# A change to a kernel

A Trainium2 kernel in raw Bass. Each change is traced through the code before it is run; then its result is given, and at the end why.

## The inputs

From the reference program:

~~~python
D_MODEL = 1024
BATCH = 1
SEQ = 256
DEPTH = 2
CTX_LEN = 256
GRID_W = 64
D_MIX = D_MODEL
DIFF_HEADS = 4
DIFF_HEAD_DIM = 32
DIFF_V_DIM = 2 * DIFF_HEAD_DIM
DIFF_WIDTH = DIFF_HEADS * DIFF_V_DIM
HGRN_HEADS = 4
HGRN_K = 128
HGRN_V = 128
HGRN_WIDTH = HGRN_HEADS * HGRN_V
HGRN_CHUNK = 32
SWA_Q_HEADS = 4
SWA_KV_HEADS = 2
SWA_GROUP = SWA_Q_HEADS // SWA_KV_HEADS
SWA_HEAD_DIM = 64
SWA_WIDTH = SWA_Q_HEADS * SWA_HEAD_DIM
WINDOW = 128
Q_BLOCK = 128
D_FF = 2816
N_EXPERTS = 8
TOP_K = 2
ROPE_BASE = 10000.0
NORM_EPS = 1e-6
IN_SIZES = (DIFF_WIDTH,) * 3 + (HGRN_WIDTH,) * 5 + (SWA_WIDTH, SWA_KV_HEADS * SWA_HEAD_DIM, SWA_KV_HEADS * SWA_HEAD_DIM)
D_IN = sum(IN_SIZES)
N_DENSE = (DEPTH + 1) // 2
N_MOE = DEPTH // 2
F32 = jnp.float32
kernel_name = 'hymba_style_diffusion_hybrid_trunk'
_drawn_inputs = setup_inputs
def setup_inputs(seed: int = 0) -> dict:
    key = jax.random.key(seed)
    ks = jax.random.split(key, 24)
    nrm = lambda k, shape, s: jax.random.normal(k, shape, F32) * s
    gain = lambda k, shape: 1.0 + 0.02 * jax.random.normal(k, shape, F32)
    return {
        'x': nrm(ks[0], (BATCH, SEQ, D_MODEL), 1.0),
        'c': nrm(ks[1], (BATCH, D_MODEL), 1.0),
        'ctx': nrm(ks[2], (BATCH, CTX_LEN, D_MODEL), 1.0),
        'c_ctx': nrm(ks[3], (D_MODEL,), 1.0),
        'ada_w': nrm(ks[4], (DEPTH, D_MODEL, 6 * D_MODEL), 0.5 * D_MODEL ** -0.5),
        'ada_b': nrm(ks[5], (DEPTH, 6 * D_MODEL), 0.02),
        'norm_mix_g': gain(ks[6], (DEPTH, D_MODEL)),
        'norm_ffn_g': gain(ks[7], (DEPTH, D_MODEL)),
        'w_in': nrm(ks[8], (DEPTH, D_MODEL, D_IN), D_MODEL ** -0.5),
        'w_out': nrm(ks[9], (DEPTH, D_MIX, D_MODEL), D_MIX ** -0.5),
        'diff_qk_norm_g': gain(ks[10], (DEPTH, 2, DIFF_HEAD_DIM)),
        'diff_lambda': nrm(ks[11], (DEPTH, 4, DIFF_HEAD_DIM), 0.1),
        'diff_subln_g': gain(ks[12], (DEPTH, DIFF_V_DIM)),
        'hgrn_lb_logits': nrm(ks[13], (2, DEPTH, HGRN_WIDTH), 0.5),
        'hgrn_norm_g': gain(ks[14], (DEPTH, HGRN_V)),
        'swa_qk_norm_g': gain(ks[15], (DEPTH, 2, SWA_HEAD_DIM)),
        'swa_sink': nrm(ks[16], (DEPTH, SWA_Q_HEADS), 0.5),
        'ffn_w1': nrm(ks[17], (N_DENSE, D_MODEL, D_FF), D_MODEL ** -0.5),
        'ffn_w3': nrm(ks[18], (N_DENSE, D_MODEL, D_FF), D_MODEL ** -0.5),
        'ffn_w2': nrm(ks[19], (N_DENSE, D_FF, D_MODEL), D_FF ** -0.5),
        'moe_router': nrm(ks[20], (N_MOE, D_MODEL, N_EXPERTS), D_MODEL ** -0.5),
        'moe_w1': nrm(ks[21], (N_MOE, N_EXPERTS, D_MODEL, D_FF), D_MODEL ** -0.5),
        'moe_w3': nrm(ks[22], (N_MOE, N_EXPERTS, D_MODEL, D_FF), D_MODEL ** -0.5),
        'moe_w2': nrm(ks[23], (N_MOE, N_EXPERTS, D_FF, D_MODEL), D_FF ** -0.5),
    }
def setup_inputs(seed=0):
    import zlib
    import numpy as np
    out = dict(_drawn_inputs(seed))
    spreads = {}
    factors = {'norm_mix_g': 6.389,
     'norm_ffn_g': 3.872,
     'diff_qk_norm_g': 8.0,
     'diff_lambda': 2.712,
     'diff_subln_g': 50.52,
     'hgrn_lb_logits': 8.0,
     'hgrn_norm_g': 6.904,
     'swa_qk_norm_g': 8.0,
     'swa_sink': 8.0}
    for name, (base, spread) in spreads.items():
        noise = np.random.default_rng([zlib.crc32(name.encode()), seed]).standard_normal(out[name].shape)
        drawn = base * np.exp(spread * noise) if base else spread * noise
        out[name] = jnp.asarray(drawn.astype(out[name].dtype))
    for name, factor in factors.items():
        out[name] = (out[name] * factor).astype(out[name].dtype)
    return out
~~~

## The kernel

This version passes the check below. Parts that the changes do not touch are left out, as marked.

~~~python
from contextlib import ExitStack
import math
import numpy as np
import concourse.bass as bass
import concourse.mybir as mybir
F32 = mybir.dt.float32
U8 = mybir.dt.uint8
BF16 = mybir.dt.bfloat16
I32 = mybir.dt.int32
ALU = mybir.AluOpType
ACT = mybir.ActivationFunctionType
AX = mybir.AxisListType
P = 128
D = 1024
KC = D // P
NT = 4
# ... lines 17 to 19 left out
D_FF = 2816
FC = D_FF // P
# ... lines 22 to 25 left out
NH = 4
C_AQK, C_AV, C_BQ, C_BI, C_BFF, C_BFB, C_BG, C_C = 0, 512, 768, 1280, 1792, 2304, 2816, 3328
LEVELS = [1, 2, 4, 8, 16, 32, 64]
FT = [(0, 512), (512, 512), (1024, 512), (1536, 512), (2048, 512), (2560, 256)]
# ... lines 30 to 32 left out
K_AT = {k: sum(K_WIDTH[j] for j in range(k)) for k in K_WIDTH}
# ... lines 34 to 82 left out
def trunk(nc, t):
    ctx = ExitStack()
    with ctx:
# ... lines 86 to 88 left out
        def S(name):
            if name not in sems:
                sems[name] = ctx.enter_context(nc.semaphore(name))
            return sems[name]
        X = sb("X", [P, NT, D])
# ... lines 94 to 114 left out
        STAT = sb("STAT", [P, 3, 96])
        PS = ctx.enter_context(nc.psum_tensor("PS", [P, 8, 512], F32))
        def B(i):
            return PS[:, i, :]
# ... lines 119 to 121 left out
        def A(at, *shape):
            n = int(np.prod(shape))
            a = int(at * 256)
            v = ARENA[:, a:a + n]
            names = "abcde"[:len(shape)]
            if len(shape) == 1:
                return v
            return v.rearrange(f"p ({' '.join(names)}) -> p {' '.join(names)}", **dict(zip(names[1:], shape[1:])))
# ... lines 130 to 144 left out
        XN = A(24, NT, D)
        HT = A(0, KC, 512)
        TMP = A(108, NT, 512)
        TMP2 = A(116, NT, 512)
        QKT = A(108, 4, 512)
        CT = A(116, 3, 512)
        AST = A(122, 6, 32, 2)
        EX = A(24, 4, 2, 512)
# ... lines 153 to 158 stand in the diff
        YT = A(24, 2, 512)
        ADAB = [A(124, 512), A(101, 512)]
        MROW = [A(126, 512), A(103, 512)]
        def parts(at, kib, *shape):
            v = ARENA[:, 256 * at:256 * (at + kib)].bitcast(BF16).rearrange(
                "p (h a b) -> p h a b", h=2, b=shape[-1])
            return v[:, 0], v[:, 1]
        ACTH, ACTL = parts(16, 44, FC, 512)
        HTH, HTL = parts(113, 16, KC, 512)
        MTH, MTL = parts(0, 16, KC, 512)
        WSPLIT = [parts(61 + 16 * i, 16, KC, 512) for i in range(2)]
        HSPLIT = [parts(145 + 8 * i, 8, KC // 2, 512) for i in range(2)]
        UT = A(93, 4, 512)
        FTMP = A(61, 8, 512)
        in_layer0 = {
# ... lines 174 to 178 left out
            "o_added": 2 * NT, "out_mm": 2 * NT}
# ... lines 180 to 183 left out
        for step in ("s", "mx", "nb", "exp", "r", "ratio", "p", "pt", "at", "pv", "o"):
            in_layer0["a_" + step] = 2 * NH * NT
        def since(L, name):
            return L * in_layer0[name]
# ... lines 188 to 195 left out
        def rows_of(v):
            return v.rearrange("p k n -> p (k n)").rearrange("p (c n) -> p c n", n=D)
        def item(key, place, pieces, used, split=False, part=lambda v: v):
            loads[place] += 16 * len(pieces)
            it = dict(place=place, full=loads[place], raw=part(RAW_AT[place]),
                      place_free=sorted({free[b] for b in BLOCKS[place] if b in free}),
                      loads=[(ada_view(RAW_AT[place]) if where == "ada" else
# ... lines 203 to 207 left out
            if split:
                kind = "H" if place[0] == "H" else "W"
                users = slot_users[kind]
                hi, lo = (HSPLIT if kind == "H" else WSPLIT)[len(users) % 2]
                it["number"] = len(slot_users["H"]) + len(slot_users["W"]) + 1
                it["hi"], it["lo"] = part(hi), part(lo)
# ... lines 214 to 228 left out
                    ("bi", "N", C_BI, 512, "act"), ("bg", "N", C_BG, 512, "act")):
                for u in (lat if key == "bg" else range(4)):
                    out.append((key, u, kind, c0, w, eng))
            return out
        def ada_view(v):
            return v.rearrange("p k n -> p (k n)").rearrange("p (k n) -> p k n", n=2048)
        def ada_item(L, j, place):
# ... lines 236 to 250 stand in the diff
                    ada_item(0, j, ("R0", "R1", "E0", "E1")[j])
            units = proj_units(L)
            for g, key in enumerate(dict.fromkeys(u[0] for u in units)):
                c0, w = next((u[3], u[4]) for u in units if u[0] == key)
                last = max(i for i, u in enumerate(units) if u[0] == key)
                if key == "c":
                    pieces = [(slice(64 * n, 64 * n + 64), cols(t["w_in"][L], C_C + 64 * h, 64))
                              for n, h in enumerate((0, 2, 1, 3))]
                    pieces.append((slice(256, 512), cols(t["w_in"][L], C_C + 256, 256)))
                else:
                    pieces = [(slice(0, w), cols(t["w_in"][L], c0, w))]
                item((key, L), f"R{g % 2}", pieces, ("proj_mm", since(L, "proj_mm") + last + 1))
                if L == 0:
                    for j in {1: (4, 5, 6, 7), 2: (8, 9), 3: (10, 11)}.get(g, ()):
                        ada_item(0, j, ("E2", "E1")[j % 2])
            n_out = NT if L == 0 else 2
            for h in range(2):
                for half in range(2):
                    item(("out", L, h, half), f"H{half}",
                         [(slice(0, 512), cols(t["w_out"][L], 512 * h, 512)[:, 4 * half:4 * half + 4, :])],
                         ("out_half", 2 * L + h + 1) if half == 0 else ("out_mm", since(L, "out_mm") + n_out * (h + 1)),
                         split=True)
            if L == 0:
                for key in FFN_LOADS:
                    n = key[-1]
                    place = {"w1": "R0", "w3": "R0", "ada": "R1", "w2": f"R{n % 2}"}[key[0]]
                    if key[0] == "ada":
                        ada_item(1, n, place)
                    elif key[0] == "w2":
                        rows = min(4 * P, D_FF - 4 * P * n)
                        src = t["ffn_w2"][0][4 * P * n:4 * P * n + rows, :].rearrange("(c p) n -> p c n", p=P)
                        item(key, place, [(None, src)], ("ffn_y_mm", n + 1), split=True,
                             part=lambda v, r=rows // P: v[:, 0:2 * r, :])
                    else:
                        f0, w = FT[n]
                        item(key, place, [(slice(0, w), cols(t["ffn_" + key[0]][0], f0, w))],
                             ("ffn_u_mm" if key[0] == "w1" else "ffn_v_mm", 4 * n + w // P),
# ... lines 288 to 292 left out
        def act_split(act, key):
# ... lines 294 to 296 left out
            act.activation(it["hi"], raw, ACT.Copy).then_inc(S("split_hi"), 1)
        def dve_split(dve, key):
            it = items[key]
            dve.wait_ge(S("split_hi"), it["number"])
            dve.tensor_tensor(it["lo"], it["raw"], it["hi"], ALU.subtract).then_inc(S("split_lo"), 1)
        def pe_parts(pe, key):
            it = items[key]
            pe.wait_ge(S("split_lo"), it["number"])
            return it["hi"], it["lo"]
        def gate(L, which, r):
            return GATE[:, which, r, :] if L == 0 else GATE[:, 0, 1 - which, :]
        ENG = ("pe", "act", "dve", "pool")
        stage_count = {e: 0 for e in ENG}
        def stage_end(eng, me):
            eng.drain().then_inc(S(f"{me}_stage_done"), 1)
            stage_count[me] += 1
            for other in ENG:
                if other != me:
                    eng.wait_ge(S(f"{other}_stage_done"), stage_count[me])
# ... lines 316 to 321 left out
        def ada_steps(L, i):
            turned = [("turned", 0, 0)]
            if i == 0:
                return turned
            return turned + [("gate", 2 * (i - 1) + half, r) for half in range(2) for r in rng(L)]
# ... lines 327 to 329 left out
        for L in range(DEPTH):
# ... lines 331 to 335 left out
        def pe_ada_mm(pe, L, j):
            i, kk = divmod(j, 4)
            w = ada_view(raw_full(pe, ("ada", L, j)))
            ps = B(ADA_ACC)
            if kk == 0:
                if 3 * L + i >= 1:
                    pe.wait_ge(S("ada_row"), 3 * L + i)
                if (L, i) in ((0, 2), (1, 0)):
                    pe.wait_ge(S("ada_cp"), ada_first[L, i])
            for n in range(2):
                for g in range(4):
                    mm = pe.matmul(ps[32 * g:32 * g + 32, :], SC[:, 2 * kk + n, :], w[:, n, 512 * g:512 * g + 512],
                                   start=kk == 0 and n == 0, stop=False)
            if kk == 3:
                if i == 0:
                    pe.wait_ge(S("adab_loaded"), 16 * (L + 1))
                for g in range(4):
                    at = K_AT[K_E12] + 2 * (4 * i + g)
                    mm = pe.matmul(ps[32 * g:32 * g + 2, :], K[0:12, at:at + 2], ADAB[L][0:12, :], start=False, stop=True)
            mm.then_inc(S("ada_mm"), 1)
        def act_ada_row(act, L, i):
            act.wait_ge(S("ada_mm"), 12 * L + 4 * i + 4)
            if 3 * L + i >= 1:
                act.wait_ge(S("ada_spread"), ada_first[L, i])
            act.activation(MROW[L], B(ADA_ACC), ACT.Copy).then_inc(S("ada_row"), 1)
        def pe_ada_spread(pe, L, i, step):
            kind, g, r = ada_steps(L, i)[step]
            n, b = ada_first[L, i] + step, ada_bank(L, i)
            if step == 0:
                pe.wait_ge(S("ada_row"), 3 * L + i + 1)
            if n >= 1:
                pe.wait_ge(S("ada_cp"), n)
            if kind == "turned":
                for c in range(4):
                    mm = pe.matmul(B(b)[:, 8 * c:8 * c + 8], MROW[L][:, P * c:P * c + P], kc(K_SEL8), start=True, stop=True)
            else:
                rows = slice(32 * g, 32 * g + 2)
                sel = K[rows, K_AT[K_SELT] + P * r:K_AT[K_SELT] + P * r + P]
                mm = pe.matmul(B(b), sel, MROW[L][rows, :], start=True, stop=True)
            mm.then_inc(S("ada_spread"), 1)
        def dve_ada_cp(dve, L, i, step):
            kind, g, r = ada_steps(L, i)[step]
            b = ada_bank(L, i)
            dve.wait_ge(S("ada_spread"), ada_first[L, i] + step + 1)
            if kind == "gate":
                half = g % 2
                dve.tensor_copy(gate(L, i - 1, r)[:, 512 * half:512 * half + 512], B(b)).then_inc(S("ada_cp"), 1)
                return
            src = B(b)[:, 0:32].rearrange("p (c m h r) -> p m h c r", c=4, m=2, h=2)
            for m in {0: (0, 1), 1: (3,), 2: (4,)}[i]:
                ins = dve.tensor_copy(MT[:, L, m, :, :].rearrange("p (h c) r -> p h c r", h=2), src[:, m % 2])
            ins.then_inc(S("ada_cp"), 1)
        def dve_ada_gain(dve, L, m):
            g = {1: GMIX, 4: GFFN}[m]
            dve.wait_ge(S("ada_cp"), ada_first[L, 0 if m == 1 else 2] + 1)
            dve.scalar_tensor_tensor(out=MT[:, L, m, :, :], in0=MT[:, L, m, :, :], scalar=1.0, in1=bc(g[:, L, :], 2, 2),
# ... lines 392 to 407 stand in the diff
            if v == 1:
                act_split(act, SPLIT_ITEMS[0])
            for k in range(1, KC, 2):
                act.wait_ge(S(n + "tp"), KC * v + k + 1)
                for r in sorted({x // 2 for x in tt}):
# ... lines 413 to 420 stand in the diff
                pool.wait_ge(S("filled"), 2)
            pool.tensor_scalar(STAT[:, 1, a:b], STAT[:, 0, a:b], 1.0 / D, EPS, ALU.mult, ALU.add).then_inc(S(n + "ms"), 1)
            pool.wait_ge(S(n + "ms"), v + 1)
            pool.tensor_tensor(STAT[:, 2, a:b], STAT[:, 1, a:b], NEGH[:, 0:b - a], ALU.pow).then_inc(S(n + "rstd"), 1)
        def dve_norm(dve, L, which):
            n, tt, v = "norm_", norm_tiles(L, which), 2 * L + which
# ... lines 427 to 429 left out
            for x in tt:
                dve.tensor_scalar(XN[:, x, :], X[:, x, :], STAT[:, 2, x:x + 1], None, ALU.mult).then_inc(S(n + "xn"), 1)
            if v == 0:
                dve_ada_cp(dve, 0, 0, 0)
                dve_ada_gain(dve, 0, 1)
                dve.wait_ge(S("ada_gained"), 1)
            if v == 1:
                dve_split(dve, SPLIT_ITEMS[0])
            for k in range(0, KC, 2):
                dve.wait_ge(S(n + "tp"), KC * v + k + 1)
                for r in sorted({x // 2 for x in tt}):
                    dve.tensor_scalar(HT[:, k, 256 * r:256 * r + 256], B(k % 4)[:, 256 * r:256 * r + 256],
                                      MT[:, L, 3 * which + 1, k, r:r + 1], MT[:, L, 3 * which, k, r:r + 1],
                                      ALU.mult, ALU.add).then_inc(S(n + "ht_dve"), 1)
        def pe_norm(pe, L, which):
            n, tt, v = "norm_", norm_tiles(L, which), 2 * L + which
            nr = len({x // 2 for x in tt})
            pe.wait_ge(S(n + "xn"), 4 * v + len(tt))
            for k in range(KC):
                if v == 0 and k == 4:
                    pe_ada_spread(pe, 0, 0, 0)
                if k >= 4:
                    pe.wait_ge(S(n + ("ht_act" if k % 2 else "ht_dve")), 8 * v + nr * ((k - 4) // 2 + 1))
                for x in tt:
# ... lines 454 to 457 left out
        def proj_places(L):
            seen = {"act": 0, "dve": 0}
            for n, (key, u, kind, c0, w, eng) in enumerate(proj_units(L)):
# ... lines 461 to 467 left out
        for i, at in ((1, (6, 6, 6, 7, 7)), (2, (16, 16, 17, 17, 18))):
            for step in range(5):
                ADA_IN_PROJ.setdefault(at[step], []).append(("spread", i, step))
        def proj_part(L, key, u, w):
            late = L == DEPTH - 1 and (key == "bq" or key in ("aqk", "c") and u in CTX_TILES)
            return slice(256, 512) if late else slice(0, 512 if key in ("bff", "bfb", "bq") else w)
# ... lines 474 to 507 left out
        def act_proj_one(act, L, n):
            key, u, kind, w, eng, bank, i = list(proj_places(L))[n]
            act.wait_ge(S("proj_mm"), since(L, "proj_mm") + n + 1)
            if key == "bq":
                part = proj_part(L, key, u, w)
                act.activation(Q[:, u, part], B(bank)[:, part], ACT.Silu).then_inc(S("proj_act"), 1)
            elif key in ("bi", "bg"):
                act.activation((V if key == "bi" else G)[:, u, :], B(bank), ACT.Copy).then_inc(S("proj_act"), 1)
# ... lines 516 to 549 left out
        def dve_qk(dve, L):
# ... lines 551 to 557 left out
            dve.tensor_reduce(STAT[:, 0, 0:64], TMP.rearrange("p a (g d) -> p (a g) d", d=32), AX.X, ALU.add).then_inc(S(n + "ss"), 1)
            dve.tensor_reduce(STAT[:, 0, 64:88].rearrange("p (a g) -> p a g", g=6),
                              TMP2[:, :, 0:384].rearrange("p a (g d) -> p a g d", d=64), AX.X, ALU.add).then_inc(S(n + "ss"), 1)
            dve.wait_ge(S(n + "rstd"), since(L, n + "rstd") + 2)
            dve.tensor_tensor(a3, a3, bc(STAT[:, 2, 0:64], 2, 32), ALU.mult).then_inc(S(n + "x"), 1)
            for x in range(NT):
                v = CQKV[:, x, 0:384].rearrange("p (g d) -> p g d", d=64)
                dve.tensor_tensor(v, v, bc(STAT[:, 2, 64 + 6 * x:70 + 6 * x], 2, 64), ALU.mult).then_inc(S(n + "x"), 1)
# ... lines 566 to 574 left out
        def pool_qk(pool, L):
            n = "qk_"
            pool.wait_ge(S(n + "ss"), since(L, n + "ss") + 2)
            pool.tensor_scalar(STAT[:, 1, 0:64], STAT[:, 0, 0:64], 1.0 / 32, EPS, ALU.mult, ALU.add).then_inc(S(n + "ms"), 1)
            pool.tensor_scalar(STAT[:, 1, 64:88], STAT[:, 0, 64:88], 1.0 / 64, EPS, ALU.mult, ALU.add).then_inc(S(n + "ms"), 1)
            pool.wait_ge(S(n + "ms"), since(L, n + "ms") + 2)
            pool.tensor_tensor(STAT[:, 2, 0:64], STAT[:, 1, 0:64], NEGH[:, :], ALU.pow).then_inc(S(n + "rstd"), 1)
            pool.tensor_tensor(STAT[:, 2, 64:88], STAT[:, 1, 64:88], NEGH[:, 0:24], ALU.pow).then_inc(S(n + "rstd"), 1)
            pool.wait_ge(S(n + "gained"), since(L, n + "gained") + 4)
            for x in LAT_TILES:
                for src, dim, g, kcos, ksin in ((AQK[:, x, :], 32, 16, K_C32, K_S32),
# ... lines 586 to 601 left out
                    pool.tensor_tensor(src, TMP[:, x, 0:w], TMP2[:, x, 0:w], ALU.add).then_inc(S(n + "rotated"), 1)
# ... lines 603 to 693 left out
        def pool_levels(pool, L):
# ... lines 695 to 746 left out
        def act_states(act, L):
            n = "s_"
            rows, nt = out_rows(L)
            act.activation(G[:, rows, :], G[:, rows, :], ACT.Silu).then_inc(S(n + "g"), 1)
            for i in range(3):
                for d in range(2):
# ... lines 753 to 755 left out
                    act.activation(KDT[:, d, :, :], B(4 * (i % 2) + d).rearrange("p (h k) -> p h k", k=P),
                                   ACT.Copy).then_inc(S(n + "kd"), 1)
            for j in range(nt):
                act.wait_ge(S(n + "o"), since(L, n + "o") + j + 1)
                for h in range(NH):
                    act.activation(SQJ[:, j, P * h:P * h + P], B(j)[:, P * h:P * h + P], ACT.Square,
                                   accum_out=STAT[:, 0, 48 + NH * j + h:49 + NH * j + h]).then_inc(S(n + "sq"), 1)
        def dve_states(dve, L):
# ... lines 764 to 766 left out
            for i in range(3):
                for d in range(2):
# ... lines 769 to 772 left out
                    for h in range(NH):
# ... lines 774 to 776 left out
                        else:
                            total = TB[d][:, NT * h + x:NT * h + x + 1]
                            dve.scalar_tensor_tensor(out=SST[:, i, d, h, :], in0=SST[:, i - 1, d, h, :], scalar=total,
                                                     in1=ps, op0=ALU.mult, op1=ALU.add).then_inc(S(n + "st"), 1)
# ... lines 781 to 787 left out
        def pool_states(pool, L):
            nt = out_rows(L)[1]
            for n, dim, a, ready in (("dp_", 64, 0, L + 1), ("s_", 128, 48, since(L, "s_sq") + NH * nt)):
                pool.wait_ge(S("dp_ss" if n == "dp_" else "s_sq"), ready)
                b = a + NH * nt
                pool.tensor_scalar(STAT[:, 1, a:b], STAT[:, 0, a:b], 1.0 / dim, EPS, ALU.mult, ALU.add).then_inc(S(n + "ms"), 1)
                pool.wait_ge(S(n + "ms"), L + 1)
                pool.tensor_tensor(STAT[:, 2, a:b], STAT[:, 1, a:b], NEGH[:, 0:b - a], ALU.pow).then_inc(S(n + "rstd"), 1)
# ... lines 796 to 798 left out
        def dve_post(dve, L, step):
# ... lines 800 to 804 left out
            elif step == 1:
                dve.wait_ge(S(n + "sq"), L + 1)
                dve.tensor_reduce(STAT[:, 0, 0:NH * nt].rearrange("p (a g) -> p a g", g=NH),
                                  sq.rearrange("p a (g d) -> p a g d", d=64), AX.X, ALU.add).then_inc(S(n + "ss"), 1)
# ... lines 809 to 812 left out
            elif step == 4:
                dve.wait_ge(S(n + "rstd"), L + 1)
                for j, x in enumerate(tiles(L)):
                    mv = MIXAC[:, x, 0:256].rearrange("p (g d) -> p g d", d=64)
                    dve.tensor_tensor(mv, mv, bc(STAT[:, 2, NH * j:NH * j + NH], 2, 64), ALU.mult).then_inc(S(n + "x"), 1)
# ... lines 818 to 837 left out
        def act_qkt(act, L):
            for b in range(0, 7, 2):
                act.wait_ge(S("t_tp"), since(L, "t_tp") + b + 1)
                act.activation(QKT[:, b, :] if b < 4 else CT[:, b - 4, :], B(b), ACT.Copy).then_inc(S("t_act"), 1)
# ... lines 842 to 848 left out
        def pe_att(pe, L):
# ... lines 850 to 854 left out
            for s in range(len(us) + 3):
# ... lines 856 to 877 left out
                if 2 <= s < len(us) + 2:
                    u = s - 2
                    pe.wait_ge(S(n + "p"), since(L, n + "p") + u + 1)
                    if u >= 1:
                        pe.wait_ge(S(n + "at"), since(L, n + "at") + u)
# ... lines 883 to 885 left out
                if s >= 3:
                    u = s - 3
                    kind, h, x = us[u]
                    pe.wait_ge(S(n + "at"), since(L, n + "at") + u + 1)
# ... lines 890 to 896 left out
        def act_att(act, L):
            n, us = "a_", units(L)
            act_proj_one(act, L, FIRST)
            for s in range(len(us) + 3):
                if s < len(us):
# ... lines 902 to 906 left out
                    if kind == "D":
                        for m in range(2):
                            ins = act.activation(EX[:, s % 4, m, 0:nk], B(2 * (s % 2) + m)[:, 0:nk], ACT.Exp,
                                                 bias=AST[:, 1, s, m:m + 1], scale=32 ** -0.5,
                                                 accum_out=AST[:, 2, s, m:m + 1])
# ... lines 912 to 919 left out
                if 2 <= s < len(us) + 2:
# ... lines 921 to 925 left out
                    act.activation(AT[:, u % 2, 0:nk], B(4)[:, 0:nk], ACT.Copy).then_inc(S(n + "at"), 1)
            act_proj_one(act, L, len(proj_units(L)) - 1)
        def dve_att(dve, L):
            n, us = "a_", units(L)
            for s in range(len(us) + 4):
# ... lines 931 to 937 left out
                if s < len(us):
# ... lines 939 to 947 left out
                    else:
                        dve.tensor_reduce(AST[:, 0, s, 0:1], B(2 * (s % 2))[:, 0:nk], AX.X, ALU.max).then_inc(S(n + "mx"), 1)
# ... lines 950 to 952 left out
                if 1 <= s <= len(us):
# ... lines 954 to 957 left out
                    if kind == "D":
# ... lines 959 to 964 left out
                        dve.scalar_tensor_tensor(out=e, in0=EX[:, u % 4, 1, 0:nk], scalar=AST[:, 5, u, 0:1], in1=e,
                                                 op0=ALU.mult, op1=ALU.add).then_inc(S(n + "p"), 1)
                    else:
                        dve.tensor_tensor(AST[:, 5, u, 0:1], AST[:, 2, u, 0:1], AST[:, 3, u, 0:1], ALU.add).then_inc(S(n + "ratio"), 1)
# ... lines 969 to 977 left out
        def pe_out(pe, L):
# ... lines 979 to 986 left out
            for h in range(2):
                for half in range(2):
                    hi, lo = pe_parts(pe, ("out", L, h, half))
                    for i, x in enumerate(ts):
                        for j in range(KC // 2):
                            k = 4 * half + j
                            for m, (a, b) in enumerate(((MTH, hi), (MTH, lo), (MTL, hi))):
# ... lines 994 to 999 left out
        def act_out(act, L):
            n, a = "o_", P * tiles(L)[0]
            for half in range(2):
                act_split(act, ("out", L, 0, half))
            for k in range(KC):
                act.wait_ge(S(n + "tp"), KC * L + k + 1)
# ... lines 1006 to 1011 stand in the diff
            for half in range(2):
                dve_split(dve, ("out", L, 0, half))
            for k in range(KC):
                dve.wait_ge(S(n + "mt_hi"), KC * L + k + 1)
                dve.tensor_tensor(MTL[:, k, a:], B(k % 4)[:, a:], MTH[:, k, a:],
                                  ALU.subtract).then_inc(S(n + "mt_lo"), 1)
            for half in range(2):
                dve_split(dve, ("out", L, 1, half))
            for h in range(2):
                for j, x in enumerate(ts):
                    i = len(ts) * h + j
                    dve.wait_ge(S("out_mm"), since(L, "out_mm") + i + 1)
                    if i >= 2:
                        dve.wait_ge(S(n + "added"), since(L, n + "added") + i - 1)
                    c = slice(512 * h, 512 * h + 512)
# ... lines 1027 to 1060 stand in the diff
                        for w in (hi, lo):
                            if c == 0 and w is lo:
                                pe.wait_ge(S("split_lo"), number)
                            for k in range(KC):
                                if i == 0 and key[0] == "w1" and w is hi:
                                    pe.wait_ge(S("in_lo"), k + 1)
                                for x in (HTH, HTL) if w is hi else (HTH,):
                                    mm = pe.matmul(B(b0 + i % 3), w[:, k, P * c:P * c + P], x[:, k, :],
# ... lines 1069 to 1135 stand in the diff
        RAW = [A(12 * s, 3 * D) for s in range(NSLOT)]
        WHI = [v.bitcast(BF16).rearrange("p (n two) -> p n two", two=2)[:, :, 1] for v in RAW]
        WLO = [A(96 + 6 * s, 3 * D // 2).bitcast(BF16) for s in range(NSLOT)]
        UA = A(144, 2, HB * SLOTS)
        AEH = UA.bitcast(BF16).rearrange("p a (n two) -> p a n two", two=2)[:, :, :, 1]
        AEL = A(152.5, HB * SLOTS).bitcast(BF16).rearrange("p (a n) -> p a n", a=2)
        HE = A(157, KC * SLOTS).bitcast(BF16).rearrange("p (k h s) -> p k h s", k=KC, h=2)
# ... lines 1143 to 1150 left out
        Y = X[:, 0:2, :]
# ... lines 1152 to 1177 left out
        def dve_route(dve):
# ... lines 1179 to 1186 left out
            for r in range(2):
                then(dve.tensor_reduce(RV[:, r, :], lg, AX.X, ALU.max))
                then(dve.tensor_tensor(RT[:, 1, :, :], lg, bc(RV[:, r, :], 2, 8), ALU.is_equal))
                then(dve.tensor_tensor(RT[:, 2, :, :], RT[:, 1, :, :], rev, ALU.mult))
                then(dve.tensor_reduce(RV[:, 2 + r, :], RT[:, 2, :, :], AX.X, ALU.max))
# ... lines 1192 to 1196 left out
            dve.tensor_tensor(RT[:, 8, :, :], RT[:, 3, :, :], RT[:, 4, :, :], ALU.add).then_inc(S("r_sel"), 1)
# ... lines 1198 to 1223 left out
        def act_route(act):
# ... lines 1225 to 1227 left out
            for j in range(4):
                act.activation(XLH[:, j // 2, 512 * (j % 2):512 * (j % 2) + 512], B(4 + j),
                               ACT.Copy).then_inc(S("r_high"), 1)
# ... lines 1231 to 1288 left out
        def pe_moe(pe):
            def uv_piece(i, q, bank0):
                pe.wait_ge(S("m_lo"), NPIECE * i + q + 1)
                hi, lo = WHI[q % NSLOT], WLO[q % NSLOT]
# ... lines 1293 to 1305 left out
            def y_piece(i, q):
                pe.wait_ge(S("m_lo"), NPIECE * i + q + 1)
                hi, lo = WHI[q % NSLOT], WLO[q % NSLOT]
                c0, c1 = YBLOCKS[q - 16]
                for c in range(c0, c1):
# ... lines 1311 to 1314 left out
                    for h in range(2):
                        at = D * (c - c0) + 512 * h
# ... lines 1317 to 1351 left out
        def act_tokens(act, i):
            for h in range(2):
                act.wait_ge(S("m_gathered"), 2 * i + h + 1)
                act.activation(HEH[:, 4 * h:4 * h + 4, :], B(GBANK + h)[:, 0:4 * SLOTS].rearrange("p (k s) -> p k s", s=SLOTS),
                               ACT.Copy).then_inc(S("m_he_hi"), 1)
        def dve_tokens(dve, i):
            for h in range(2):
                dve.wait_ge(S("m_he_hi"), 2 * i + h + 1)
                dve.tensor_tensor(HEL[:, 4 * h:4 * h + 4, :], B(GBANK + h)[:, 0:4 * SLOTS].rearrange("p (k s) -> p k s", s=SLOTS),
                                  HEH[:, 4 * h:4 * h + 4, :], ALU.subtract).then_inc(S("m_he_lo"), 1)
# ... lines 1362 to 1365 left out
        def act_output(act):
            for h in range(2):
                act.activation(YE[0:SLOTS, 512 * h:512 * h + 512], B(YBANK + h)[0:SLOTS, :], ACT.Copy).then_inc(S("m_ye"), 1)
        def act_silu_u(act, i, half):
            for n, (b0, b1) in enumerate(GROUPS):
                act.wait_ge(S("m_full"), FULL * i + 6 * half + n + 1)
                act.activation(UA[:, half, SLOTS * b0:SLOTS * b1], B(UBANK + n)[:, 0:SLOTS * (b1 - b0)],
                               ACT.Silu).then_inc(S("m_u"), 1)
        def dve_add(dve, x, count):
            for h in range(2):
                dve.wait_ge(S("m_scattered"), count + h + 1)
                v = Y[:, x, 512 * h:512 * h + 512]
                dve.tensor_tensor(v, B(YBANK + h), v, ALU.add).then_inc(S("m_added"), 1)
        def dve_hidden(dve, i, half):
# ... lines 1380 to 1385 left out
            dve.tensor_tensor(AEL[:, half, :], UA[:, half, :], AEH[:, half, :], ALU.subtract).then_inc(S("m_ae_lo"), 1)
# ... lines 1387 to 1398 left out
        def dve_moe(dve):
            def body(i, e):
                for q in range(NPIECE):
                    n = piece_words(q)
                    dve.wait_ge(S(f"m_raw{q % NSLOT}"), 16 * (3 * i + q // NSLOT + 1))
                    dve.tensor_tensor(WLO[q % NSLOT][:, 0:n], RAW[q % NSLOT][:, 0:n], WHI[q % NSLOT][:, 0:n],
                                      ALU.subtract).then_inc(S("m_lo"), 1)
# ... lines 1406 to 1429 left out
        def dve_moe_last(dve):
            for j in range(4):
                v = Y[:, j // 2, 512 * (j % 2):512 * (j % 2) + 512]
                dve.tensor_tensor(v, B(4 + j), v, ALU.add).then_inc(S("y_added"), 1)
            dve.wait_ge(S("y_added"), 4)
        def dve_last(dve):
            dve.tensor_tensor(Y, Y, gate(1, 1, 1).unsqueeze(1).to_broadcast([P, 2, D]), ALU.mult).then_inc(S("y_gated"), 1)
            dve.wait_ge(S("y_gated"), 1)
            dve.tensor_tensor(X[:, 2:4, :], X[:, 2:4, :], Y, ALU.add).then_inc(S("x_done"), 1)
# ... lines 1439 to 1455 left out
        def dve_setup(dve):
# ... lines 1457 to 1472 left out
            dve.tensor_tensor(LBT[:, 2, :, :], l1, LBT[:, 0, :, :], ALU.subtract).then_inc(S("lb_ready"), 1)
# ... lines 1474 to 1496 left out
        def act_silu_c(act):
            act.wait_ge(S("filled"), 1)
            act.wait_ge(S("vecs_copied"), 1)
            act.activation(SC[:, :, 0:2], B(ROWS_BANK)[:, 0:16].rearrange("p (r k) -> p k r", r=2),
                           ACT.Silu).then_inc(S("sc_ready"), 1)
# ... lines 1502 to 1509 left out
        def _(sp):
# ... lines 1511 to 1513 left out
            sp.dma_start(X[:, 0:2, :], t["ctx"][0].rearrange("(a p) n -> p a n", p=P)).then_inc(S("ctx_loaded"), 16)
            sp.dma_start(X[:, 2:4, :], t["x"][0].rearrange("(a p) n -> p a n", p=P)).then_inc(S("x_loaded"), 16)
# ... lines 1516 to 1529 left out
            sp.dma_start(t["out"][0].rearrange("(a p) n -> p a n", p=P), X[:, 2:4, :]).then_inc(S("stored"), 16)
            sp.wait_ge(S("stored"), 16)
        @block.tensor
        def _(pe):
# ... lines 1534 to 1536 left out
            for j in range(4):
                pe_ada_mm(pe, 0, j)
            for L in range(DEPTH):
                for stage in (lambda e, l: pe_norm(e, l, 0), pe_mix, pe_levels, pe_states, pe_out):
                    stage(pe, L)
                    stage_end(pe, "pe")
# ... lines 1543 to 1549 left out
                stage_end(pe, "pe")
            pe_moe_first(pe)
            stage_end(pe, "pe")
            pe_moe(pe)
            stage_end(pe, "pe")
            pe_moe_last(pe)
            stage_end(pe, "pe")
        @block.scalar
        def _(act):
            act_load(act)
            act_silu_c(act)
            for L in range(DEPTH):
                for stage in (lambda e, l: act_norm(e, l, 0), act_mix, None, act_states, act_out):
                    if stage:
                        stage(act, L)
                    stage_end(act, "act")
# ... lines 1566 to 1569 left out
                    act_route(act)
                stage_end(act, "act")
            act_tokens(act, 0)
            stage_end(act, "act")
            act_moe(act)
            stage_end(act, "act")
            stage_end(act, "act")
# ... lines 1577 to 1587 stand in the diff
        @block.vector
        def _(dve):
            dve_fill(dve)
            for L in range(DEPTH):
                dve_norm(dve, L, 0)
                stage_end(dve, "dve")
                dve_mix(dve, L)
                stage_end(dve, "dve")
                dve_levels(dve, L)
                stage_end(dve, "dve")
                dve_states(dve, L)
                stage_end(dve, "dve")
                dve_out(dve, L)
                stage_end(dve, "dve")
# ... lines 1602 to 1606 left out
                stage_end(dve, "dve")
# ... lines 1608 to 1610 left out
            stage_end(dve, "dve")
            dve_moe(dve)
            stage_end(dve, "dve")
            stage_end(dve, "dve")
# ... lines 1615 to 1619 left out
def kernel(**inputs):
# ... lines 1621 to 1629 left out
    t["out"] = nc.dram_tensor("out_x", (1, 256, D), F32, kind="ExternalOutput").ap()
# ... lines 1631 to 1633 left out
~~~

## The check

Each version is built for the chip and then run in the instruction-level simulator with its race detector on. The run must end, and the outputs must be finite and agree with the reference within bounds. A version can fail by a data race, a semaphore race, a deadlock, NaN or inf, wrong values, a read of memory that it has not written, or a refusal by the build. The simulator fills memory that was never written with NaN and refuses most reads of bytes that still belong to an earlier tile.

## Change 1, to the kernel above

~~~diff
--- before.py
+++ after.py
@@ -153,6 +153,7 @@
         AT = A(124, 2, 512)
         SQ = A(124, NT, 256)
         SQJ = A(40, NT, 512)
+        SQX = [A(0, NT, D), A(93, NT, D)]
         LAMV = A(68, DEPTH, 4, 32)
         ROWS = A(57, P)
         MASKF = A(60, len(LEVELS) * P)
@@ -236,15 +237,11 @@
             i, kk = divmod(j, 4)
             src = t["ada_w"][L].rearrange("(k p) n -> p k n", p=P)[:, 2 * kk:2 * kk + 2, 2048 * i:2048 * i + 2048]
             item(("ada", L, j), place, [("ada", src)], ("ada_mm", 12 * L + j + 1))
-        FFN_ITEMS = []
-        for n in range(len(FT)):
-            FFN_ITEMS += [("w1", n), ("ada", 1, 2 * n), ("w3", n), ("ada", 1, 2 * n + 1)]
-        FFN_ITEMS += [("w2", n) for n in range(6)]
-        SPLIT_ITEMS = [key for key in FFN_ITEMS if key[0] != "ada"]
-        FFN_LOADS = [SPLIT_ITEMS[0], ("ada", 1, 0), SPLIT_ITEMS[1]]
-        for j in range(1, 12):
-            FFN_LOADS += [SPLIT_ITEMS[j + 1], ("ada", 1, j)]
-        FFN_LOADS += SPLIT_ITEMS[13:]
+        SPLIT_ITEMS = [(w, n) for n in range(len(FT)) for w in ("w1", "w3")] + [("w2", n) for n in range(6)]
+        ADA_CHUNKS = {40 * (j + 1) // 12: j for j in range(12)}
+        FFN_LOADS = [(4 * (m - 2) + 1, 0, key) for m, key in enumerate(SPLIT_ITEMS)]
+        FFN_LOADS += [(0 if j == 0 else 40 * j // 12, 1, ("ada", 1, j)) for j in range(12)]
+        FFN_LOADS = [key for _, _, key in sorted(FFN_LOADS, key=lambda load: load[:2])]
         for L in range(DEPTH):
             if L == 0:
                 for j in range(4):
@@ -392,16 +389,24 @@
                                      op0=ALU.add, op1=ALU.mult).then_inc(S("ada_gained"), 1)
         def norm_tiles(L, which):
             return list(range(NT)) if which == 0 else list(tiles(L))
+        def act_squares(act, v):
+            L, which = divmod(v, 2)
+            tt = norm_tiles(L, which)
+            for j, x in enumerate(tt):
+                if v == 0 and x % 2 == 0:
+                    act.wait_ge(S("ctx_loaded" if x == 0 else "x_loaded"), 16)
+                if v == 2:
+                    act.wait_ge(S("ffn_added"), 2 * x + 2)
+                if which == 1:
+                    act.wait_ge(S("o_added"), since(L, "o_added") + len(tt) + j + 1)
+                act.activation(SQX[v > 0][:, x, :], X[:, x, :], ACT.Square,
+                               accum_out=STAT[:, 0, x:x + 1]).then_inc(S("norm_ss"), 1)
         def act_norm(act, L, which):
             n, tt, v = "norm_", norm_tiles(L, which), 2 * L + which
             if v == 0:
                 act_setup(act)
-            for x in tt:
-                if v == 0 and x % 2 == 0:
-                    act.wait_ge(S("ctx_loaded" if x == 0 else "x_loaded"), 16)
-                act.activation(A(0, D), X[:, x, :], ACT.Square,
-                               accum_out=STAT[:, 0, x:x + 1]).then_inc(S(n + "ss"), 1)
-                act.wait_ge(S(n + "ss"), 4 * v + tt.index(x) + 1)
+            if v == 0:
+                act_squares(act, 0)
             if v == 0:
                 act_ada_row(act, 0, 0)
                 act.wait_ge(S("ada_gained"), 1)
@@ -413,8 +418,9 @@
                     act.activation(HT[:, k, 256 * r:256 * r + 256], B(k % 4)[:, 256 * r:256 * r + 256], ACT.Identity,
                                    bias=MT[:, L, 3 * which, k, r:r + 1],
                                    scale=MT[:, L, 3 * which + 1, k, r:r + 1]).then_inc(S(n + "ht_act"), 1)
-        def pool_norm(pool, L, which):
-            n, tt, v = "norm_", norm_tiles(L, which), 2 * L + which
+        def pool_norm(pool, v):
+            n, (L, which) = "norm_", divmod(v, 2)
+            tt = norm_tiles(L, which)
             a, b = tt[0], tt[-1] + 1
             pool.wait_ge(S(n + "ss"), 4 * v + len(tt))
             if v == 0:
@@ -1006,6 +1012,7 @@
                 act.activation(MTH[:, k, a:], B(k % 4)[:, a:], ACT.Copy).then_inc(S(n + "mt_hi"), 1)
             for half in range(2):
                 act_split(act, ("out", L, 1, half))
+            act_squares(act, 2 * L + 1)
         def dve_out(dve, L):
             n, ts = "o_", list(tiles(L))
             a = P * ts[0]
@@ -1027,34 +1034,52 @@
                     dve.tensor_tensor(YT[:, i % 2, :], B(i), gate(L, 0, x // 2)[:, c], ALU.mult).then_inc(S(n + "gated"), 1)
                     dve.wait_ge(S(n + "gated"), since(L, n + "gated") + i + 1)
                     dve.tensor_tensor(X[:, x, c], X[:, x, c], YT[:, i % 2, :], ALU.add).then_inc(S(n + "added"), 1)
+        def ffn_chunks(key):
+            m = SPLIT_ITEMS.index(key)
+            return range(4 * m, 4 * m + FT[key[1]][1] // P)
         def pe_ffn(pe):
             pending = []
-            for key in FFN_ITEMS:
-                if key[0] == "ada":
-                    pe_ada_mm(pe, 1, key[2])
-                    if key[2] % 4 == 3:
-                        pending = [(key[2] // 4, step) for step in range(len(ada_steps(1, key[2] // 4)))]
-                elif key[0] == "w2":
+            for key in SPLIT_ITEMS:
+                if key[0] == "w2":
                     if key[1] == 0:
                         for i, step in pending:
                             pe_ada_spread(pe, 1, i, step)
                         pe.wait_ge(S("ada_cp"), ada_end(1, 2))
                     hi, lo = (v.rearrange("p k n -> p (k n)") for v in pe_parts(pe, key))
-                    for c in range(4 * key[1], min(4 * key[1] + 4, FC)):
-                        if c == 0 or c >= 20:
-                            pe.wait_ge(S("ffn_lo"), FC - 2 if c == 0 else c + 1)
+                    cs = range(4 * key[1], min(4 * key[1] + 4, FC))
+                    last = key[1] == 5
+                    def y_block(c, x):
+                        for n, (a, w) in enumerate(((ACTH, hi), (ACTH, lo), (ACTL, hi))):
+                            for h in range(2):
+                                at = D * (c - 4 * key[1]) + 512 * h
+                                mm = pe.matmul(B(2 * x + h), a[:, c, P * x:P * x + P], w[:, at:at + 512],
+                                               start=c == 0 and n == 0, stop=c == FC - 1 and n == 2)
+                        return mm
+                    if last:
+                        pe.wait_ge(S("ffn_lo"), FC)
                         for x in range(NT):
-                            for n, (a, w) in enumerate(((ACTH, hi), (ACTH, lo), (ACTL, hi))):
-                                for h in range(2):
-                                    at = D * (c - 4 * key[1]) + 512 * h
-                                    mm = pe.matmul(B(2 * x + h), a[:, c, P * x:P * x + P], w[:, at:at + 512],
-                                                   start=c == 0 and n == 0, stop=c == FC - 1 and n == 2)
+                            for c in cs:
+                                mm = y_block(c, x)
+                            mm.then_inc(S("ffn_y"), 1)
+                        continue
+                    for c in cs:
+                        if c == 0:
+                            pe.wait_ge(S("ffn_lo"), FC - 2)
+                        for x in range(NT):
+                            mm = y_block(c, x)
                     mm.then_inc(S("ffn_y_mm"), 1)
                 else:
                     b0, sem, ev = (0, "ffn_u_mm", "ffn_u") if key[0] == "w1" else (3, "ffn_v_mm", "ffn_act")
                     hi, lo, number = items[key]["hi"], items[key]["lo"], items[key]["number"]
                     pe.wait_ge(S("split_hi"), number)
-                    for c in range(FT[key[1]][1] // P):
+                    for c, chunk in enumerate(ffn_chunks(key)):
+                        if chunk in ADA_CHUNKS:
+                            j = ADA_CHUNKS[chunk]
+                            pe_ada_mm(pe, 1, j)
+                            if j % 4 == 3:
+                                pending = [(j // 4, step) for step in range(len(ada_steps(1, j // 4)))]
+                        elif pending:
+                            pe_ada_spread(pe, 1, *pending.pop(0))
                         i = 4 * key[1] + c
                         if i >= 3:
                             pe.wait_ge(S(ev), i - 2)
@@ -1069,67 +1094,72 @@
                                                    start=k == 0 and w is hi and x is HTH,
                                                    stop=k == KC - 1 and w is lo)
                         mm.then_inc(S(sem), 1)
-                        if pending:
-                            i_ada, step = pending.pop(0)
-                            pe_ada_spread(pe, 1, i_ada, step)
         def act_ffn(act):
             for k in range(KC):
                 act.wait_ge(S("norm_ht_act" if k % 2 else "norm_ht_dve"), 8 + 2 * (k // 2 + 1))
                 act.activation(HTH[:, k, :], HT[:, k, :], ACT.Copy).then_inc(S("in_hi"), 1)
-            for key in FFN_ITEMS:
-                if key in SPLIT_ITEMS[:-1]:
+            for key in SPLIT_ITEMS:
+                if key != SPLIT_ITEMS[-1]:
                     act_split(act, SPLIT_ITEMS[SPLIT_ITEMS.index(key) + 1])
-                if key[0] == "ada":
-                    if key[2] % 4 == 3:
-                        act_ada_row(act, 1, key[2] // 4)
-                elif key[0] != "w2":
-                    for i in range(4 * key[1], min(4 * key[1] + 4, FC)):
-                        if key[0] == "w1":
-                            act.wait_ge(S("ffn_u_mm"), i + 1)
-                            if i >= 4:
-                                act.wait_ge(S("ffn_lo"), i - 3)
-                            act.activation(UT[:, i % 4, :], B(i % 3), ACT.Silu).then_inc(S("ffn_u"), 1)
-                        else:
-                            act.wait_ge(S("ffn_act"), i + 1)
-                            act.activation(ACTH[:, i, :], UT[:, i % 4, :], ACT.Copy).then_inc(S("ffn_hi"), 1)
+                if key[0] == "w2":
+                    continue
+                for c, chunk in enumerate(ffn_chunks(key)):
+                    if ADA_CHUNKS.get(chunk, 0) % 4 == 3:
+                        act_ada_row(act, 1, ADA_CHUNKS[chunk] // 4)
+                    i = 4 * key[1] + c
+                    if key[0] == "w1":
+                        act.wait_ge(S("ffn_u_mm"), i + 1)
+                        if i >= 4:
+                            act.wait_ge(S("ffn_lo"), i - 3)
+                        act.activation(UT[:, i % 4, :], B(i % 3), ACT.Silu).then_inc(S("ffn_u"), 1)
+                    else:
+                        act.wait_ge(S("ffn_act"), i + 1)
+                        act.activation(ACTH[:, i, :], UT[:, i % 4, :], ACT.Copy).then_inc(S("ffn_hi"), 1)
         def dve_ffn(dve):
             for k in range(KC):
                 dve.wait_ge(S("in_hi"), k + 1)
                 dve.tensor_tensor(HTL[:, k, :], HT[:, k, :], HTH[:, k, :], ALU.subtract).then_inc(S("in_lo"), 1)
-            pending = None
-            for key in FFN_ITEMS:
-                if key in SPLIT_ITEMS[:-1]:
+            pending = []
+            for key in SPLIT_ITEMS:
+                if key == ("w2", 0):
+                    for i, step in pending:
+                        dve_ada_cp(dve, 1, i, step)
+                    dve_ada_gain(dve, 1, 4)
+                if key != SPLIT_ITEMS[-1]:
                     dve_split(dve, SPLIT_ITEMS[SPLIT_ITEMS.index(key) + 1])
-                if key[0] == "ada":
-                    if key[2] % 4 == 3:
-                        pending = key[2] // 4
-                else:
-                    if pending is not None:
-                        for step in range(len(ada_steps(1, pending))):
-                            dve_ada_cp(dve, 1, pending, step)
-                        if pending != 1:
-                            dve_ada_gain(dve, 1, 1 if pending == 0 else 4)
-                        pending = None
+                if key[0] == "w2":
+                    continue
+                chunks = ffn_chunks(key)
+                for c, chunk in enumerate(chunks):
+                    if ADA_CHUNKS.get(chunk, 0) % 4 == 3:
+                        j = ADA_CHUNKS[chunk]
+                        pending = [(j // 4, step) for step in range(len(ada_steps(1, j // 4)))]
+                    elif pending and chunk not in ADA_CHUNKS:
+                        i_ada, step = pending.pop(0)
+                        dve_ada_cp(dve, 1, i_ada, step)
+                        if i_ada == 0:
+                            dve_ada_gain(dve, 1, 1)
                     if key[0] == "w3":
-                        chunks = range(4 * key[1], min(4 * key[1] + 4, FC))
-                        for i in chunks:
-                            dve.wait_ge(S("ffn_u"), i + 1)
-                            dve.wait_ge(S("ffn_v_mm"), i + 1)
-                            dve.tensor_tensor(UT[:, i % 4, :], B(3 + i % 3), UT[:, i % 4, :],
-                                              ALU.mult).then_inc(S("ffn_act"), 1)
-                        for i in chunks:
-                            dve.wait_ge(S("ffn_hi"), i + 1)
-                            dve.tensor_tensor(ACTL[:, i, :], UT[:, i % 4, :], ACTH[:, i, :],
-                                              ALU.subtract).then_inc(S("ffn_lo"), 1)
-            dve.wait_ge(S("ffn_y_mm"), 6)
-            for i in range(8):
-                x, h = i // 2, i % 2
-                dve.tensor_tensor(FTMP[:, i, :], B(i), gate(0, 1, x // 2)[:, 512 * h:512 * h + 512],
-                                  ALU.mult).then_inc(S("ffn_gated"), 1)
-            for i in range(8):
-                x, c = i // 2, slice(512 * (i % 2), 512 * (i % 2) + 512)
-                dve.wait_ge(S("ffn_gated"), i + 1)
-                dve.tensor_tensor(X[:, x, c], X[:, x, c], FTMP[:, i, :], ALU.add)
+                        i = 4 * key[1] + c
+                        dve.wait_ge(S("ffn_u"), i + 1)
+                        dve.wait_ge(S("ffn_v_mm"), i + 1)
+                        dve.tensor_tensor(UT[:, i % 4, :], B(3 + i % 3), UT[:, i % 4, :],
+                                          ALU.mult).then_inc(S("ffn_act"), 1)
+                if key[0] == "w3":
+                    for c in range(len(chunks)):
+                        i = 4 * key[1] + c
+                        dve.wait_ge(S("ffn_hi"), i + 1)
+                        dve.tensor_tensor(ACTL[:, i, :], UT[:, i % 4, :], ACTH[:, i, :],
+                                          ALU.subtract).then_inc(S("ffn_lo"), 1)
+            for x in range(NT):
+                dve.wait_ge(S("ffn_y"), x + 1)
+                for h in range(2):
+                    dve.tensor_tensor(FTMP[:, 2 * x + h, :], B(2 * x + h), gate(0, 1, x // 2)[:, 512 * h:512 * h + 512],
+                                      ALU.mult).then_inc(S("ffn_gated"), 1)
+                for h in range(2):
+                    c = slice(512 * h, 512 * h + 512)
+                    dve.wait_ge(S("ffn_gated"), 2 * x + h + 1)
+                    dve.tensor_tensor(X[:, x, c], X[:, x, c], FTMP[:, 2 * x + h, :], ALU.add).then_inc(S("ffn_added"), 1)
         SLOTS = 96
         NPIECE, NSLOT = 24, 8
         HALF, HB = D_FF // 2, FC // 2
@@ -1577,11 +1607,16 @@
         @block.gpsimd
         def _(pool):
             for L in range(DEPTH):
-                for stage in (lambda e, l: pool_norm(e, l, 0), pool_qk, pool_levels, pool_states, None):
-                    if stage:
-                        stage(pool, L)
+                if L == 0:
+                    pool_norm(pool, 0)
+                stage_end(pool, "pool")
+                for stage in (pool_qk, pool_levels, pool_states):
+                    stage(pool, L)
                     stage_end(pool, "pool")
-                pool_norm(pool, L, 1)
+                pool_norm(pool, 2 * L + 1)
+                stage_end(pool, "pool")
+                if L == 0:
+                    pool_norm(pool, 2)
                 stage_end(pool, "pool")
             for _ in range(3):
                 stage_end(pool, "pool")
~~~

### Trace

1. The diff in order.
 - New `SQX`: `A(0, NT, D)` and `A(93, NT, D)`, 16 KiB per partition each.
 - `FFN_ITEMS` goes. `SPLIT_ITEMS`, `ADA_CHUNKS` and a sorted `FFN_LOADS` replace it (places R0, R1).
 - New `act_squares(act, v)`: reads X, writes `SQX` and `STAT[:, 0, x]`, increments `norm_ss`. `act_norm` loses its squares except through `if v == 0`.
 - `pool_norm` takes `v`.
 - `act_out` ends with `act_squares(act, 2 * L + 1)`.
 - `pe_ffn`: adaLN work is placed by chunk; the last w2 block runs per tile and increments `ffn_y`.
 - `act_ffn` and `dve_ffn` follow the chunks; the tail waits `ffn_y` and increments `ffn_added`.
 - gpsimd program: norms 1, 2 and 3 move one stage earlier.

2. Chunk numbering. `SPLIT_ITEMS` has 12 w1/w3 keys, then 6 w2 keys. `ffn_chunks` gives 0..3 for m=0, 12..15 for m=3, 40,41 for m=10 and 44,45 for m=11. `ADA_CHUNKS` keys are 3, 6, 10, 13, 16, 20, 23, 26, 30, 33, 36, 40. All twelve are chunks that exist, so every `pe_ada_mm(pe, 1, j)` is issued once and in order.

3. Can PE and ACT block each other round the adaLN row? At chunk 13 PE issues j=3, bringing `ada_mm` to 16. ACT at chunk 13 runs `act_ada_row(act, 1, 0)`, which waits for `12 * 1 + 0 + 4` = 16. PE at chunk 14 pops the single `turned` step and waits `ada_row` for 4, which that row gives. ACT gets there after `ffn_act` 5 (i=4), which DVE makes from chunk 12's matmul, already issued by PE. DVE takes the same step at chunk 14. Middle trip: j=7 at chunk 26, steps from 27. Last: j=11 at chunk 40, steps from 41, then 44 and 45; leftovers are flushed by PE and DVE at `("w2", 0)`. `rng` is left out, but both sides use `ada_steps`, so the lists agree. No cycle here.

4. Loads. The sort keys give w1_0 (-7), w3_0 (-3), ada 0 (0), w1_1 (1), ada 1 (3), w3_1 (5), ada 2 (6). Ada 1 into R1 needs `ada_mm` 13, which comes at chunk 3, within w1_0; `pe_ada_mm` j=1 is wanted only at chunk 6. w3_1 behind it is wanted by the split issued when key m=2 begins. At the end, ada 11 (36) and w3_5 (37) come before w2_0 (41) and w2_1 (45). The order follows consumption, so the queue does not block itself.

5. The last w2 block. `ffn_y_mm` now reaches only 5, while the tail waits `ffn_y` for `x + 1`, with four increments, one per tile. The item for w2_5 still names `("ffn_y_mm", 6)`; whether any load waits on it stands in left-out lines. No W split comes after it in the printed lists. In the tail each tile's two gated products are waited for at `2 * x + h + 1` before the add, and PE waits `ffn_lo` for 22 before c=20. This tail is ordered.

6. Does `SQX[1]` at 93..109 KiB meet live bytes? It covers `UT` (93..101), `ADAB[1]` (101..103) and `MROW[1]` (103..105). For v=1 it is written in the out stage, before UT and MROW[1] are used by the FFN, and after `o_added`, by which time the transposes have been consumed. The DMA of `ADAB[1]` is issued in lines left out, so its order against these writes cannot be settled; a possible race stays open at this place.

7. `norm_ss`, writers against waits. The pool waits `pool.wait_ge(S(n + "ss"), 4 * v + len(tt))`: 4 for v=0, 8 for v=1, 12 for v=2, and 14 for v=3 (step 6 of the old counting, with two tiles). The increments come only from `act_squares`. Its printed calls are `act_squares(act, 0)` under `if v == 0` in `act_norm`, and `act_squares(act, 2 * L + 1)` in `act_out`, which gives v=1 and v=3.

8. Who issues v=2? The function prepares for it: `if v == 2: act.wait_ge(S("ffn_added"), 2 * x + 2)`. `act_norm(act, 1, 0)` has v=2, but its square loop was replaced by the `v == 0` guard. `act_ffn` is printed whole in the diff: it ends at the `ffn_hi` activation, directly followed by `def dve_ffn`, with no call. The scalar program's left-out lines are unchanged by the diff, and `act_squares` is a name this diff introduces, so an unchanged line of the passing version does not name it. Nothing calls it with v=2.

9. Consequence by numbers. After the L=0 out stage `norm_ss` is 4 + 4 = 8. The pool passes `pool_norm(pool, 1)` at 8, ends stage 5, then runs `if L == 0: pool_norm(pool, 2)` and waits for 12. The only later increments are v=3's two, in `act_out` of L=1, and even they would give 10. The pool's `stage_end` comes after that wait, so its sixth `pool_stage_done` increment never arrives. PE, ACT and DVE finish the FFN and then wait in `stage_end` on `pool_stage_done` for 6. ACT therefore never reaches L=1. All four engines are stuck.

10. Stage count, as a check that this wait is not skipped: per layer the pool has 1 + 3 + 1 + 1 = 6 `stage_end` calls, as before, so the stages line up and `pool_norm(pool, 2)` does stand in the sixth stage, ahead of its barrier.

11. Weighing. The missing v=2 squares stop the run on every schedule, at the end of the first layer's FFN. The `ADAB[1]` overlap is met earlier but is only possible, since its DMA is unseen. The forecast is a hang: the pool waiting on `norm_ss` for 12 with 8 delivered.

Verdict before the run: it deadlocks (chance of passing: 3 in 100).

### Result

The version failed with a data race.

~~~text
PsumBankConflict: PSUM bank conflict (core 0): DVE READ(PS) and the earlier PE WRITE(PS) both use PSUM bank 3, partitions 0-31, and nothing orders them: the earlier instruction is PE instruction #2485 and engine DVE is only synchronized with PE instructions through #2473.
Prior Instruction I-3298 :  PE Matmult out=[dt.float32@PS_set+1536:[[4096, 128], [1, 512]]] in=[dt.bfloat16@ARENA_set+31744:[[82432, 128], [1, 512]], dt.bfloat16@ARENA_set+19584:[[82432, 128], [1, 128]]] start_tensor_calc=False stop_tensor_calc=False tile_size=(128, 128) tile_position=(0, 0) 
Current Instruction I-8544 : DVE TensorTensor wait:S[ffn_v_mm]>=22 out=[dt.float32@ARENA_set+24320:[[41216, 128], [1, 512]]] in=[dt.float32@PS_set+1536:[[4096, 128], [1, 512]], dt.float32@ARENA_set+24320:[[41216, 128], [1, 512]]] op=AluOpType.mult  update:S[ffn_act]++1
~~~

## Trying a fix

The PE write is `w2` block 0, chunk 0, tile 1, half 1: `B(3)`. The DVE read is product i=21, also `B(3)`. Before the change, DVE made the final `ada_cp` copies after all products, so PE's `ada_cp` wait covered them. Now pending steps are popped by chunk, likely ending at chunk 45, ahead of product 21; `ffn_lo` 20 leaves that product uncounted too. PE must wait for `ffn_act` 22; raising `ffn_lo` to 22 would also wait for unneeded subtractions. Two counts also fall short. As steps 8 and 9 found, nothing issues the v=2 squares, so `norm_ss` stops at 8 before the wait for 12; `act_ffn` must issue them. `w2` 5 records `ffn_y_mm` 6, but PE gives 5; it should name `ffn_y` 4, although likely nothing waits on it.

~~~diff
--- before.py
+++ after.py
@@ -277,5 +277,5 @@
                         rows = min(4 * P, D_FF - 4 * P * n)
                         src = t["ffn_w2"][0][4 * P * n:4 * P * n + rows, :].rearrange("(c p) n -> p c n", p=P)
-                        item(key, place, [(None, src)], ("ffn_y_mm", n + 1), split=True,
+                        item(key, place, [(None, src)], ("ffn_y", NT) if n == 5 else ("ffn_y_mm", n + 1), split=True,
                              part=lambda v, r=rows // P: v[:, 0:2 * r, :])
                     else:
@@ -1066,4 +1066,5 @@
                         if c == 0:
                             pe.wait_ge(S("ffn_lo"), FC - 2)
+                            pe.wait_ge(S("ffn_act"), FC)
                         for x in range(NT):
                             mm = y_block(c, x)
@@ -1116,4 +1117,5 @@
                         act.wait_ge(S("ffn_act"), i + 1)
                         act.activation(ACTH[:, i, :], UT[:, i % 4, :], ACT.Copy).then_inc(S("ffn_hi"), 1)
+            act_squares(act, 2)
         def dve_ffn(dve):
             for k in range(KC):
~~~

All 22 products precede the first `w2` write, and their inputs are issued before PE waits, so no cycle forms. The squares bring `norm_ss` to 12; each waits for its tile's second `ffn_added`, after the last uses of `UT`, `ADAB[1]` and `MROW[1]`. The total then reaches 14 for v=3. The main risk: the `SQX[1]` writes may meet early expert loads into slot 7, at 84 to 96 KiB, whose waits are not printed. Passing is more likely than not. Chance of passing: 77 in 100.

The patched version passed the check.

The patch cures both faults: the run ends without the race, and the v=2 squares bring `norm_ss` to 12. The patched version was not run on a chip. It gives up the overlap of the first `w2` matmuls with the last product, which was the fault only at `B(3)`. The `ffn_y` hunk, offered on a guess that "likely nothing waits on it", was not tested alone, so no run shows that it is needed.

## Why change 1 failed

A wait for at least a count covers only what is ordered before the counted increments: where they sit on compute instructions or a drain, the compute that stands ahead of them in the queue that makes them, and what that queue had itself waited for. In the old `dve_ffn` the last `ada_cp` increments stood behind every multiply, so PE's wait for `ada_end(1, 2)` protected the banks although it names only the adaLN copies. In the new `dve_ffn` the last of them stands ahead of product 21. That there are three steps, ending at chunk 45, rests on `rng`, which is left out; the reported race agrees with it, since a copy left over to `("w2", 0)` would have covered the product.

The second fault is a count that no producer can reach: a wait for more increments than are ever issued never passes, and it holds every engine at the barrier behind it.

The fault could give wrong values on a chip. The first `w2` matmul in `B(3)` has `start` set and could replace the `w3` result there before DVE reads it for product 21. The Trainium skill's PSUM page also gives a collision error and wrong data for two engines in one bank and quadrant at once.

The trace in hindsight. No step visited the wait on `ffn_lo` for `FC - 2`, which is 20 for the first w2 block before and after the change, nor which banks `y_block` reuses. Step 3 placed the last adaLN steps at chunks 41, 44 and 45 but asked only about a cycle. It did not ask what the `ada_cp` wait had been protecting. Step 5 checked the tail alone and called it ordered.

Setting `B(2 * x + h)` beside `B(3 + i % 3)` for i=21, and the pop above the multiply in `dve_ffn`, would have shown the race.

Steps 7, 8 and 10 hold: nothing called `act_squares` with v=2. The patched version adds that call. The hang itself was not run. Step 9 assumed the FFN would finish first, and step 11 ranked the hang first although the race comes earlier in the FFN. The `ADAB[1]` overlap of step 6 stays in the patched version, where the race detector reported nothing.

To carry over. When a change moves instructions whose semaphore another engine waits on, list what that wait also covered by queue order, above all the last readers of PSUM banks about to be rewritten.
